# A change to a kernel

A Trainium2 kernel in raw Bass. Each change is traced through the code before it is run; then its result is given, and at the end why.

## The inputs

From the reference program:

~~~python
D_MODEL = 1024
BATCH = 1
SEQ = 1024
DEPTH = 2
CHUNK = 64
CONV_W = 4
EPS = 1e-6
F32 = jnp.float32
GDN_HEADS = 4
GDN_DK = 128
GDN_DV = 128
GDN_W = GDN_HEADS * GDN_DV
SSD_HEADS = 16
SSD_P = 64
SSD_N = 128
SSD_GROUPS = 2
SSD_W = SSD_HEADS * SSD_P
RET_HEADS = 4
RET_DK = 128
RET_DV = 128
RET_W = RET_HEADS * RET_DV
ROPE_BASE = 10000.0
MIX_W = GDN_W + SSD_W + RET_W
GDN_SIZES = [GDN_HEADS * GDN_DK, GDN_HEADS * GDN_DK, GDN_W, GDN_W, GDN_HEADS, GDN_HEADS]
SSD_SIZES = [SSD_W, SSD_GROUPS * SSD_N, SSD_GROUPS * SSD_N, SSD_W, SSD_HEADS]
RET_SIZES = [RET_HEADS * RET_DK, RET_HEADS * RET_DK, RET_W, RET_W]
IN_SIZES = GDN_SIZES + SSD_SIZES + RET_SIZES
N_IN = sum(IN_SIZES)
GDN_CONV_CH = 2 * GDN_HEADS * GDN_DK + GDN_W
SSD_CONV_CH = SSD_W + 2 * SSD_GROUPS * SSD_N
kernel_name = "hybrid_gdn_ssd_retention_parallel_groups"
_drawn_inputs = setup_inputs
def setup_inputs(seed: int = 0) -> dict:
    key = jax.random.key(seed)
    ks = jax.random.split(key, 16)
    nrm = jax.random.normal
    def inv_softplus_dt(k, shape):
        dt = jnp.exp(jax.random.uniform(k, shape, F32, np.log(1e-3), np.log(1e-1)))
        return dt + jnp.log(-jnp.expm1(-dt))
    return {
        "x": nrm(ks[0], (BATCH, SEQ, D_MODEL), F32),
        "pre_norm": 1.0 + 0.05 * nrm(ks[1], (DEPTH, D_MODEL), F32),
        "post_norm": 1.0 + 0.05 * nrm(ks[2], (DEPTH, D_MODEL), F32),
        "w_in": nrm(ks[3], (DEPTH, D_MODEL, N_IN), F32) * D_MODEL ** -0.5,
        "gdn_conv": nrm(ks[4], (DEPTH, CONV_W, GDN_CONV_CH), F32) * CONV_W ** -0.5,
        "gdn_A_log": jnp.log(jax.random.uniform(ks[5], (DEPTH, GDN_HEADS), F32, 1.0, 16.0)),
        "gdn_dt_bias": inv_softplus_dt(ks[6], (DEPTH, GDN_HEADS)),
        "gdn_norm": 1.0 + 0.05 * nrm(ks[7], (DEPTH, GDN_DV), F32),
        "ssd_conv": nrm(ks[8], (DEPTH, CONV_W, SSD_CONV_CH), F32) * CONV_W ** -0.5,
        "ssd_conv_b": 0.02 * nrm(ks[9], (DEPTH, SSD_CONV_CH), F32),
        "ssd_A_log": jnp.log(jax.random.uniform(ks[10], (DEPTH, SSD_HEADS), F32, 1.0, 16.0)),
        "ssd_dt_bias": inv_softplus_dt(ks[11], (DEPTH, SSD_HEADS)),
        "ssd_D": 1.0 + 0.1 * nrm(ks[12], (DEPTH, SSD_HEADS), F32),
        "ssd_norm": 1.0 + 0.05 * nrm(ks[13], (DEPTH, SSD_W), F32),
        "ret_norm": 1.0 + 0.05 * nrm(ks[14], (DEPTH, RET_DV), F32),
        "w_out": nrm(ks[15], (DEPTH, MIX_W, D_MODEL), F32) * MIX_W ** -0.5,
    }
def setup_inputs(seed=0):
    import zlib
    import numpy as np
    out = dict(_drawn_inputs(seed))
    spreads = {}
    factors = {'gdn_norm': 2.947, 'ret_norm': 3.054, 'ssd_conv_b': 3.076}
    for name, (base, spread) in spreads.items():
        noise = np.random.default_rng([zlib.crc32(name.encode()), seed]).standard_normal(out[name].shape)
        drawn = base * np.exp(spread * noise) if base else spread * noise
        out[name] = __import__('jax').numpy.asarray(drawn.astype(out[name].dtype))
    for name, factor in factors.items():
        out[name] = (out[name] * factor).astype(out[name].dtype)
    return out
~~~

## The kernel

This version passes the check below. Parts that the changes do not touch are left out, as marked.

~~~python
from contextlib import ExitStack
import numpy as np
import concourse.bass as bass
from concourse import mybir
ALU = mybir.AluOpType
ACT = mybir.ActivationFunctionType
F32 = mybir.dt.float32
F32R = mybir.dt.float32r
P = 128
D, SEQ, DEPTH = 1024, 1024, 2
HALF = 512
NT = HALF // P
KD = D // P
PARTS = DEPTH * SEQ // HALF
EPS = 1e-6
GH, SH, RH = 4, 16, 4
SG, SP = 2, 64
HG = SH // SG
DK = 128
NDEC = GH + SH
NSM = GH + NDEC
LEVELS = 7
TAPS = 4
GROUPS = 4
PC = 256
N_GDN_PC, N_GZ, N_BC, N_SZ, N_SX, N_RET = 6, 2, 2, 2, 2, 8
PIECES = ([("gz", 0)] + [("gdn", i) for i in range(4)] + [("gz", 1)] + [("gdn", i) for i in range(4, N_GDN_PC)]
# ... lines 28 to 30 left out
AT = {piece: i for i, piece in enumerate(PIECES)}
W_RING = 2
Q = KD
SBUF = 224 * 1024 - 1
UNITS = D // PC
SLOTS = 2
MIX_BANKS = (2, 3, 4, 5, 6)
LAM = [1.0 - 2.0 ** (-5.0 - h) for h in range(RH)]
C_ID, C_UP, C_LOW, C_ONE, C_PW = 0, 128, 256, 384, 512
C_PW2 = C_PW + 8
C_ZERO = C_PW2 + 8
C_LEV = C_ZERO + 4
C_DM = C_LEV + LEVELS * 128
C_QD = C_DM + RH * 128
C_KD = C_QD + RH * 128
C_END = C_KD + RH
ROPE = NT * (DK // 2 + DK)
Q_CONV, Q_BIAS, Q_PRE, Q_MIX = 0, 96, 108, 116
Q_END = Q_MIX + 16
R_A, R_DT, R_D, R_END = 0, NDEC, 2 * NDEC, 2 * NDEC + SH
def constants():
    c = np.zeros((P, C_END), np.float32)
    r = np.arange(P)
    c[:, C_ID:C_ID + P] = np.eye(P)
    c[:, C_UP:C_UP + P] = r[:, None] <= r[None, :]
    c[:, C_LOW:C_LOW + P] = r[:, None] > r[None, :]
    c[:, C_ONE:C_ONE + P] = 1.0
    for k in range(LEVELS):
        b = 1 << k
        same = (r[:, None] // (2 * b)) == (r[None, :] // (2 * b))
        upper = same & (r[:, None] // b % 2 == 0) & (r[None, :] // b % 2 == 1)
# ... lines 62 to 70 left out
    half = DK // 2
# ... lines 72 to 108 left out
def front_steps():
    out = []
    def add(step, *needs):
        out.append((step, needs))
# ... lines 113 to 120 left out
    for p in range(PARTS):
        for i, piece in enumerate(PIECES):
            for half in range(2):
# ... lines 124 to 148 left out
                        add(("small_turn", p))
                    if (i, half, q) == (2, 0, 3):
                        add(("small2", p))
                if (i, half) == (0, 1):
                    add(("small", p))
    return out
def make_plan():
    mix = [s for p in range(PARTS) for s in mixing_steps(p)]
    front = front_steps()
    plan, at, outs, tail = [], {}, [], []
    clock = {"pe": 0, "act": 0, "dve": 0, "pool": 0, "port": 0, "dma": 0, "table": None}
    def run(engine, work, *after, shared=False):
        begin = max([clock[engine], clock["port"] if shared else 0] + [at.get(e, 0) for e in after])
        clock[engine] = begin + work
        if shared:
            clock["port"] = begin + work - 100
        return clock[engine] + 60
    def act(work, *after, table=None):
        if table and table != clock["table"]:
            clock["table"] = table
            work += TABLE
        return run("act", work, *after)
    def dma(work, *after):
        return run("dma", work, *after) + 1700
    def load_piece(n, after=()):
        for half in range(2):
            at["w_in", n, half] = dma(MB if n // len(PIECES) % 2 else MB // 2, *after)
    def needs(step):
# ... lines 177 to 196 left out
        if k == "split_out":
            return [("raw", out_no(step))]
        if k in ("gdn_decay", "gdn_turn"):
            return [("small2", p) if k == "gdn_decay" else ("silu", 24 * p + 3 * r[0] + 2)]
        if k == "gdn_x0":
            return [("xt", p, r[0])]
        if k == "gdn_p":
# ... lines 204 to 222 left out
        if k == "x_turn":
            return [("silu", 24 * p + 19 + 4 * r[0])]
        if k == "ssd_l":
            return [("xt_ssd", p, *r)]
        if k == "ssd_exp":
            return [("ssd_diff", p, *r)]
        if k == "ssd_mask":
# ... lines 230 to 253 left out
    def play(step):
        k, p = step[:2]
        r = step[2:]
        after = needs(step)
        pe = lambda w: run("pe", w, *after, "banks")
        dve = lambda w, *e: run("dve", w, *e)
        both = lambda w, *e: run("dve", w, *e, shared=True)
        pool = lambda w, *e: run("pool", w, *e, shared=True)
        def mark(name, time):
            at[name] = time
        def put(name, time, engine, work):
            at["_"] = time
            at[name] = run(engine, work, "_")
# ... lines 267 to 286 left out
            mark("n", act(470, "n", table="exp"))
            mark(("small_turn", p), dve(4200, "n"))
        elif k == "small2":
            mark("n", pe(600))
            mark(("small2", p), act(620, "n", table="exp"))
        elif k == "proj":
            i, half, q = r
            n = len(PIECES) * p + i
            end = pe(SLICE)
# ... lines 296 to 331 left out
                    at["unit", u + 1] = dma(MB // 2, "n")
            mark(("acc", p, r[2]) if r[0] == GROUPS - 1 and r[1] == UNITS - 1 else "n", dve(640, "n"))
        elif k == "gdn_decay":
            mark("n", pe(4 * TURN))
            mark("n", dve(640, "n"))
            mark("n", both(640, "n"))
            mark("n", act(600, "n", table="exp"))
            mark(("et", p, r[0]), pool(1290, "n"))
        elif k == "gdn_turn":
            mark("n", pe(12 * TURN))
            mark("n", act(1100, "n"))
# ... lines 343 to 379 left out
            mark("n", pe(LINE) + 100)
            mark(("gdn_oo", p, r[0]), pe(LINE) + 100)
            mark(("state", p, *r), dve(300, "n"))
        elif k == "gdn_fin1":
            mark("n", dve(650, *after))
            both(650, "n")
            mark(("gdn_squares", p, r[0]), act(600, "n"))
        elif k in ("gdn_fin2", "ret_fin2"):
# ... lines 388 to 403 left out
                mark("n", pe(4 * TURN) + 100)
                mark(("xt_ssd", p, r[0], c), act(500, "n"))
        elif k == "ssd_l":
            mark("n", pe(8 * TURN))
            mark("x", both(600))
            pool(1050, "x")
            mark("n", dve(1250, "n"))
            mark(("ssd_diff", p, *r), both(700, "n"))
        elif k == "ssd_exp":
            mark(("ssd_exp", p, *r), act(1060, *after, table="exp"))
        elif k == "ssd_mask":
            mark(("ssd_lg", p, *r), both(1200, *after))
        elif k == "ssd_y":
            g, c = r
            mark("z", pe(4 * LINE))
            mark("y", pe(8 * LINE))
            mark("w", pe(4 * LINE))
            dve(640, "z")
            both(700)
            mark("x", pool(1050))
# ... lines 424 to 467 left out
    done, smalls = {("small", -1)}, -1
# ... lines 469 to 472 left out
    def bank_due(step):
        tags = [tag for pool, tag in bank_uses(step) if pool == "mix"]
        times = []
        for j, tag in enumerate(tags):
            n = len(held) + j - len(MIX_BANKS)
            if 0 <= n < len(held):
                times.append(at.get(("emptied", held[n]), FAR) - 440 * j)
        return max(times, default=0)
    def emit(step):
        plan.append(step)
        at["banks"] = bank_due(step)
        play(step)
        done.add(step)
        for pool, tag in bank_uses(step):
            if pool == "mix":
                held.append(tag)
                if (step[0], tag[-1]) != ("gdn_turn", "v"):
                    at["emptied", tag] = clock["act" if emptied_by_act(step, tag) else "dve"] + 60
        if step[0] == "gdn_x0":
            at["emptied", ("gdn_turn", *step[1:], "v")] = clock["dve"] + 60
        if step[0] == "split_small":
            nonlocal smalls
            smalls = step[1]
        for chain, s in side_steps(step):
            sides[chain].append(s)
        if step[0] == "out" and step[4] == NT // 2 - 1:
            p, u = divmod(out_no(step) + 1, GROUPS * UNITS)
            if p % 2 == 0 and p < PARTS:
                sides["unit"].append(("split_out", p, *divmod(u, UNITS)))
        if step[0] == "mix_turn":
            outs.extend(("out", *step[1:3], u, tp) for u in range(UNITS) for tp in range(NT // 2))
    def known(step):
        k, p = step[:2]
        r = step[2:]
        need = {"gdn_turn": lambda: half_after(p, AT["gdn", (3 * r[0] + 2) // 2], (3 * r[0] + 2) % 2),
                "gdn_decay": lambda: ("small2", p),
                "split_out": lambda: ("small2", p) if r == (0, 0) else None,
                "gdn_p": lambda: ("gdn_fin1", p, r[0] - 1) if r[1] == 1 and r[0] else None,
                "gdn_fin1": lambda: ("proj", p, AT["gz", r[0] // 2], 1, Q - 1),
# ... lines 512 to 525 left out
        return need is None or need in done
    def due(step):
        return max([at.get(e, 0) for e in needs(step)] + [bank_due(step)])
    mix_at = front_at = apart = 0
    while mix_at < len(mix) or front_at < len(front) or outs or turns or any(sides.values()):
# ... lines 531 to 540 left out
        step = mix[mix_at] if mix_at < len(mix) and known(mix[mix_at]) else None
# ... lines 542 to 546 left out
        wait = due(step) - now if step else OUT_WAIT + 1
        late = not front_needs and due(front[front_at][0]) > now + LATE
        stuck = any(n and n[0] not in ("split", "rescale") for n in front_needs) or front_at == len(front)
        unit = outs[0] if outs and ("small", smalls) in done and (outs[0][1] % 2 or ("split_out", *outs[0][1:4]) in done) else None
        if unit and due(unit) <= now + NEAR and (late or stuck or wait > OUT_WAIT and apart >= APART):
            emit(outs.pop(0))
            apart = 0
# ... lines 554 to 557 left out
        elif front_needs and front_needs[0] and front_needs[0][0] in ("split", "rescale"):
# ... lines 559 to 565 left out
    return plan
def emptied_by_act(step, tag):
    k = step[0]
    return (k in ("small", "small2", "gdn_x0", "x_turn") or k == "gdn_p" and tag != step
            or (k, tag[-1]) in (("gdn_turn", "q"), ("gdn_s", "q"), ("bc_turn", 0), ("ret_turn", "k")))
def half_after(p, i, half):
    return ("proj", p, i + half, 1 - half, Q - 1)
OUT_WAIT = 2500
LATE = 1000
SPLIT_FROM = 7
APART = 10
NEAR = 300
FAR = 1e12
SLICE, LINE, TURN, UNIT, TABLE, MB = 705, 224, 109, 24 * 119, 1283, 3200
TAIL = (PARTS * GROUPS - 1) * UNITS
def out_no(step):
    return (step[1] * GROUPS + step[2]) * UNITS + step[3]
def unit_split_no(u):
    return u - GROUPS * UNITS * ((u // (GROUPS * UNITS) + 1) // 2)
def split_no(n):
    return n - len(PIECES) * ((n // len(PIECES) + 1) // 2)
def loads_done(n):
    return sum(32 if m // len(PIECES) % 2 else 16 for m in range(n % W_RING, n + 1, W_RING))
def kept_done(n):
    return sum(32 for m in range(n % W_RING, n + 1, W_RING) if m // len(PIECES) % 2 == 0)
def slot_of(p, i, half):
    kind = PIECES[i][0]
    if kind == "gdn":
        return 10 * p + (2 * PIECES[i][1] + half) // 3
    if kind == "sx":
        return 10 * p + 4 + PIECES[i][1]
    if kind == "ret":
        return 10 * p + 6 + PIECES[i][1] // 2
    return None
def slot_reader(n):
    p, j = divmod(n, 10)
    if j < 4:
        return ("gdn_gram", p, j)
    if j < 6:
        return ("x_turn", p, j - 4)
    return ("ret_o", p, j - 6, NT - 1)
def gate_of(p, i):
    kind = PIECES[i][0]
    return {"gz": 4 * p, "sz": 4 * p + 1 + (PIECES[i][1] if kind == "sz" else 0), "ret": 4 * p + 3}.get(kind)
def frees(p, i, half):
    need = []
    n = slot_of(p, i, half)
    if n is not None and n >= SLOTS:
        need.append(slot_reader(n - SLOTS))
    g = gate_of(p, i)
    if g is not None and g >= 2:
        need.append(("mix_turn", (g - 2) // 4, (g - 2) % 4))
    if PIECES[i][0] == "bc" and p:
        need.append(("ssd_y", p - 1, SG - 1, NT - 1))
    return need
def no_state(step):
    return step[1] % 2 == 0 and step[3] == 0
def bank_uses(step):
    k = step[0]
    if k == "norm":
        return [("mix", (*step, j)) for j in range(2)]
    if k in ("small", "small_turn", "small2", "gdn_decay", "gdn_x0", "gdn_xx", "gdn_v"):
        return [("mix", step)]
    if k == "gdn_p":
        return [("mix", step)] + [("mix", (*step, "t"))] * (step[3] > 1)
# ... lines 631 to 645 left out
        return [("mix", (*step, j)) for j in range(2)]
    if k == "x_turn":
        return [("mix", (*step, c)) for c in range(NT)]
    if k == "ssd_l":
        return [("mix", (*step, j)) for j in range(2)]
    if k == "ssd_y":
        return [("mix", (*step, j)) for j in "zyw"]
    if k == "ret_turn":
# ... lines 654 to 659 left out
def hybrid_kernel(nc, x, w_in, w_small, w_out, cons, rope, pars, rows, post_norm, out):
# ... lines 661 to 668 left out
            counts[pool] += 1
    x1 = nc.dram_tensor("x_mid", (SEQ, D), F32, kind="Internal").ap()
    wo_split = nc.dram_tensor("wo_split", (GROUPS * UNITS, 2, P, 4 * PC), F32, kind="Internal").ap()
    w_split = nc.dram_tensor("w_split", (len(PIECES), 2, P, KD * PC), F32, kind="Internal").ap()
    with ExitStack() as ctx:
        def sb(name, *shape, dtype=F32):
            return ctx.enter_context(nc.sbuf_tensor(name, [P, *shape], dtype))
        def sem(name):
            return ctx.enter_context(nc.semaphore(name))
        ps = ctx.enter_context(nc.psum_tensor("ps", [P, 8, 512], F32))
        at = -(-(SBUF - nc.sbuf_bytes_remaining) // 32) * 32
# ... lines 680 to 685 left out
        con = sb("con", C_END)
# ... lines 687 to 705 left out
        dt = sb("dt", NT, NDEC)
        dg = sb("dg", NT, NDEC)
        dec = sb("dec", 3, NT, NDEC)
        cum = sb("cum", NT, NDEC)
        ss = sb("ss", 16)
        fss = sb("fss", NT)
        rs = sb("rs", 16)
# ... lines 713 to 717 left out
        et = sb("et", GH, NT, P)
# ... lines 719 to 723 left out
        flat = wk[:, :, :, :].rearrange("p a c n -> p (a c n)")
# ... lines 725 to 728 left out
        LGs = (flat[:, 4096:5120], flat[:, 5120:6144])
# ... lines 730 to 736 left out
        smT = flat[0:NSM, 2560:3072]
        small = flat[:, 3072:3072 + NT * NSM].rearrange("p (t n) -> p t n", t=NT)
        rot = raw[:, 0, 0:512]
        filled = [sem(f"filled{b}") for b in range(8)]
        emptied = [sem(f"emptied{b}") for b in range(8)]
        loaded = sem("consts_loaded")
        w_in_sem = [[sem(f"piece_loaded{i}_{j}") for j in range(2)] for i in range(W_RING)]
# ... lines 744 to 749 left out
        last_in = [sem(f"x_last_loaded{i}") for i in range(NT)]
        pars_in, later = sem("pars_loaded"), sem("later_consts_loaded")
        xf_in = sem("xf_loaded")
        x_stored = [sem(f"x_stored{t}") for t in range(NT)]
        rope_in, post_in = sem("rope_loaded"), sem("post_loaded")
        act_step, dve_step, pool_step = sem("act_step"), sem("dve_step"), sem("pool_step")
        names = ["nega_ready", "x_squares", "x_rstd", "x_normed", "sm_abs", "sm_exp", "sm_beta_exp", "sm_decays",
                 "conv_begun", "conv_done", "silu_done", "gdn_k_squares", "gdn_sums", "gdn_rstd", "gdn_diff", "gdn_exp", "gdn_et", "gdn_xt", "gdn_kq", "o_gated",
                 "gdn_used", "o_squares", "o_mean", "o_rstd", "o_mixed", "ssd_diff", "ssd_exp", "ssd_lg", "ssd_xdt", "ssd_xw", "ssd_xd",
                 "ssd_state", "ssd_ygated", "ssd_squares", "ssd_chunk_squares", "ssd_mean", "ssd_rstd", "ssd_mixed", "ret_rot", "ret_sum", "ret_kd",
                 "gdn_state", "ret_state", "f_squares", "f_rstd", "f_done",
                 "states_clear", "w_hi_ready", "w_lo_ready", "wsm_hi_ready", "wsm_lo_ready",
                 "wo_hi_ready", "wo_lo_ready", "mix_hi"]
        S = {n: sem(n) for n in names}
        ident = con[:, C_ID:C_ID + P]
        upper = con[:, C_UP:C_UP + P]
        lower = con[:, C_LOW:C_LOW + P]
        ones = con[:, C_ONE:C_ONE + P]
        pw = con[:, C_PW:C_PW + 8]
        pw2 = con[:, C_PW2:C_PW2 + 8]
        def bank(tag):
            return ps[:, bank_of[tag], :]
        def bank4(tag, n=NT):
            return bank(tag).rearrange("p (c n) -> p c n", c=n)
        def wait_filled(eng, tag):
            eng.wait_ge(filled[bank_of[tag]], use_of[tag] + 1)
        def wait_emptied(eng, tag):
            eng.wait_ge(emptied[bank_of[tag]], use_of[tag] + 1)
        def empty(ins, tag):
            ins.then_inc(emptied[bank_of[tag]], 1)
        def over_rows(a, n=NT):
            return a.unsqueeze(1).broadcast_to([P, n, a.shape[1]])
        def over_cols(a, m=P):
            return a.unsqueeze(2).broadcast_to([P, a.shape[1], m])
# ... lines 784 to 797 left out
        where = {s: i for i, s in enumerate(plan)}
        units, loads = [], []
# ... lines 800 to 832 left out
        for p in range(PARTS):
            loads.append((where["mix_turn", p, 2], p, ("post", p)))
            loads.append((where["gdn_decay", p, 0], p, ("rope", p)))
        loads.append((-3, PARTS, ("later", 0)))
        loads.sort()
        block = ctx.enter_context(nc.Block())
        def ssd_before(s):
            m = NT * (SG * s[1] + s[2]) + s[3] - 1
            return ("ssd_y", m // (NT * SG), m // NT % SG, m % NT)
        def slot_wait(eng, n):
            if n is None or n < SLOTS:
                return
            r = slot_reader(n - SLOTS)
            if r[0] == "gdn_gram":
                wait_filled(eng, (*r, 1))
                eng.wait_ge(S["gdn_kq"], GH * r[1] + r[2] + 1)
            elif r[0] == "x_turn":
                wait_filled(eng, (*r, NT - 1))
            else:
                wait_filled(eng, r)
        def gate_wait(eng, G):
            if G >= 2:
                wait_filled(eng, ("mix_turn", (G - 2) // 4, (G - 2) % 4, NT - 1))
        def x_rows(p, t):
            r = (p % 2) * HALF + t * P
            return (x if p < 2 else x1)[r:r + P, :]
        def tail_parts(u):
            at = (slice(None), u // 2, slice(u % 2 * 4 * PC, (u % 2 + 1) * 4 * PC))
            return w_hi[at], w_lo[at]
        def kept_units(n):
            return sum(units[m][0] == "out" and units[m][1] % 2 == 0 for m in range(n % 2, n + 1, 2))
        @block.sync
        def _(sp):
            for _, n, key in loads:
# ... lines 867 to 893 left out
                    if p:
                        sp.wait_ge(S["ret_sum"], 2 * RH * p)
                    sp.dma_start(rp[:], rope[p % 2]).then_inc(rope_in, 16)
                elif kind == "store":
                    t = key[2]
                    sp.wait_ge(S["f_done"], NT * p + t + 1)
                    r = (p % 2) * HALF + t * P
# ... lines 901 to 949 left out
        def loaded_unit(eng, u):
            n = unit_no[u]
            eng.wait_ge(wo_in[n % 2], 16 * (n // 2 + 1))
        def wsm_parts(p):
            r, n = unit_no["small", p] % 2, KD * NSM
            return wo[:, r, 0:n], wo_parts[:, r, 0:n], wo_parts[:, r, n:2 * n]
        @block.tensor
        def _(pe):
            last_use = {}
            def opened(tag):
                if use_of[tag]:
                    pe.wait_ge(emptied[bank_of[tag]], use_of[tag])
                return bank(tag)
            def close(ins, tag):
                ins.then_inc(filled[bank_of[tag]], 1)
            def mm(o, a, b, start=True, stop=True):
                return nc.tensor.matmul(o, a, b, start=start, stop=stop)
            def turn(o, a):
                return nc.tensor.transpose(o, a, ident)
            pe.wait_ge(loaded, 16)
            for s in plan:
# ... lines 971 to 995 left out
                elif k == "small2":
                    pe.wait_ge(S["sm_decays"], p + 1)
                    b = opened(s)
                    n = NT * NDEC
                    for j, m in enumerate((upper, lower, ones)):
                        i = mm(b[:, j * n:(j + 1) * n], m, dg[:].rearrange("p t n -> p (t n)"))
                    close(i, s)
                elif k == "proj":
# ... lines 1004 to 1055 left out
                            mm(o, m_hi, lo[:, kk, :], False, False)
                            i = mm(o, m_lo, hi[:, kk, :], False, kk == 3)
                    close(i, s)
                elif k == "gdn_decay":
                    h = s[2]
                    wait_emptied(pe, ("small2", p))
                    b = opened(s)
                    for c in range(NT):
                        i = turn(b[:, c * P:(c + 1) * P], cum[:, c, h:h + 1].broadcast_to([P, P]))
                    close(i, s)
                elif k == "gdn_turn":
                    h = s[2]
                    n = 10 * p + h
                    pe.wait_ge(S["silu_done"], 24 * p + 3 * h + 3)
                    for name in "kqv":
                        j = "qkv".index(name)
# ... lines 1072 to 1147 left out
                elif k == "mix_turn":
                    G = 4 * p + s[2]
# ... lines 1150 to 1172 left out
                elif k == "x_turn":
# ... lines 1174 to 1176 left out
                    for c in range(NT):
                        tag = (*s, c)
                        b = opened(tag)
                        for j in range(4):
                            i = turn(b[:, j * P:(j + 1) * P], slot[:, n % SLOTS, j * HALF + c * P:j * HALF + (c + 1) * P])
                        close(i, tag)
                elif k == "ssd_l":
                    g, c = s[2:]
                    for j in range(2):
                        tag = (*s, j)
                        b = opened(tag)
                        for hh in range(4):
                            h = GH + HG * g + 4 * j + hh
                            i = turn(b[:, hh * P:(hh + 1) * P], cum[:, c, h:h + 1].broadcast_to([P, P]))
                        close(i, tag)
                elif k == "ssd_y":
                    g, c = s[2:]
# ... lines 1194 to 1204 left out
                    LG = LGs[m % 2]
# ... lines 1206 to 1254 left out
        def _(dve):
            n_step = [0]
            def chain(ins):
                n_step[0] += 1
                ins.then_inc(dve_step, 1)
                dve.wait_ge(dve_step, n_step[0])
            tt, ts, stt = nc.vector.tensor_tensor, nc.vector.tensor_scalar, nc.vector.scalar_tensor_tensor
            def clear_states():
                nc.vector.memset(st_s[:].rearrange("p a b -> p (a b)"), 0.0).then_inc(S["states_clear"], 1)
            def mean_eps(src, dst, width, name):
                ts(dst, src, 1.0 / width, EPS, ALU.mult, ALU.add).then_inc(S[name], 1)
            def masked_gram(m, c):
                dve.wait_ge(S["ssd_exp"], m + 1)
                L3 = LGs[m % 2].rearrange("p (h n) -> p h n", h=HG)
                tt(L3, L3, over_rows(gT[:, c, :], HG), ALU.mult).then_inc(S["ssd_lg"], 1)
# ... lines 1270 to 1274 left out
            for s in plan:
# ... lines 1276 to 1363 left out
                        dve.sem_inc(S["ret_rot"], 1)
                elif k == "gdn_decay":
                    h = s[2]
                    wait_filled(dve, s)
                    empty(tt(et[:, h], bank4(s), over_cols(cum[:, :, h]), ALU.subtract), s)
                    wait_emptied(dve, s)
                    ts(et[:, h], et[:, h], 0.0, None, ALU.min).then_inc(S["gdn_diff"], 1)
                elif k == "gdn_turn":
                    h = s[2]
                    n = GH * p + h
# ... lines 1374 to 1386 left out
                    chain(nc.vector.tensor_reduce(gss[:, 4:8], junk[:, 0, :].rearrange("p (c n) -> p c n", c=NT),
                                                  mybir.AxisListType.X, ALU.add))
                    ts(gss[:, 4:8], gss[:, 4:8], EPS, None, ALU.add).then_inc(S["gdn_sums"], 1)
                    tag = (*s, "k")
                    empty(tt(kdc, bank4(tag), over_cols(dec[:, 1, :, h]), ALU.mult), tag)
                elif k == "gdn_gram":
                    h = s[2]
                    n = GH * p + h
                    own = sc[:, n % 2]
                    if n == 0:
                        dve.wait_ge(later, 16 * DEPTH)
                    dve.wait_ge(S["gdn_et"], n + 1)
                    tag = (*s, 0)
                    wait_filled(dve, tag)
                    for c in range(NT):
# ... lines 1402 to 1533 left out
                elif k == "ssd_y":
                    g, c = s[2:]
                    m = NT * (SG * p + g) + c
                    G = 4 * p + 1 + g
# ... lines 1538 to 1565 left out
                elif k == "ssd_l":
# ... lines 1567 to 1573 left out
                        dve.wait_ge(S["ssd_xw"], m - 1)
                        wait_filled(dve, (*ssd_before(ssd_before(s)), "y"))
                    tt(v8(xdt[m % 2]), v8(xt[:, c, :]), per_head(dt[:, c, heads]), ALU.mult).then_inc(S["ssd_xdt"], 1)
                    for j in range(2):
                        tag = (*s, j)
                        wait_filled(dve, tag)
                        own = slice(GH + HG * g + 4 * j, GH + HG * g + 4 * j + 4)
                        empty(tt(LGs[m % 2][:, j * 512:(j + 1) * 512].rearrange("p (h n) -> p h n", h=4), bank4(tag),
                                 over_cols(cum[:, c, own]), ALU.subtract), tag)
                    wait_emptied(dve, tag)
                    ts(LGs[m % 2], LGs[m % 2], 0.0, None, ALU.min).then_inc(S["ssd_diff"], 1)
                elif k == "ssd_mask":
                    g, c = s[2:]
# ... lines 1587 to 1620 left out
        def _(act):
            A = nc.scalar.activation
            n_step = [0]
            def chain(ins):
                n_step[0] += 1
                ins.then_inc(act_step, 1)
                act.wait_ge(act_step, n_step[0])
            silu_at = None
            junk_read = []
            def square_into_junk(read_by):
                if junk_read:
                    act.wait_ge(*junk_read.pop())
                junk_read.append(read_by)
# ... lines 1634 to 1637 left out
            for s in plan:
# ... lines 1639 to 1645 left out
                    A(junk[:].rearrange("p a b -> p (a b)"), x_tile(n), ACT.Square, accum_out=xss[:, 2 * (n % 2):2 * (n % 2) + 1]).then_inc(S["x_squares"], 1)
# ... lines 1647 to 1649 left out
                    A(x_tile(n), x_tile(n), ACT.Copy, scale=xrs[:, n % 2:n % 2 + 1]).then_inc(S["x_normed"], 1)
# ... lines 1651 to 1690 left out
                elif k == "split_small":
                    loaded_unit(act, ("small", p))
                    w, _, hi = wsm_parts(p)
                    A(hi, w, ACT.Copy).then_inc(S["wsm_hi_ready"], 1)
                elif k == "small2":
                    wait_filled(act, s)
                    A(cum[:].rearrange("p t n -> p (t n)"), bank(s)[:, 0:NT * NDEC], ACT.Copy)
                    empty(A(dec[:].rearrange("p j t n -> p (j t n)"), bank(s)[:, 0:3 * NT * NDEC], ACT.Exp), s)
                elif k == "proj" and s[4] == Q - 1:
                    i, half = s[2], s[3]
                    tag = s[:4]
# ... lines 1702 to 1726 left out
                    elif kind in ("gz", "sz"):
                        j = PIECES[i][-1]
                        G = gate_of(p, i)
# ... lines 1730 to 1732 left out
                    elif PIECES[i][1] % 2:
                        h = PIECES[i][1] // 2
                        G = gate_of(p, i)
# ... lines 1736 to 1799 left out
                elif k == "ssd_exp":
                    g, c = s[2:]
                    m = NT * (SG * p + g) + c
                    LG = LGs[m % 2]
                    act.wait_ge(S["ssd_diff"], m + 1)
                    A(LG, LG, ACT.Exp).then_inc(S["ssd_exp"], 1)
                elif k == "ssd_norm1":
                    n = SG * p + s[2]
                    G = 4 * p + 1 + s[2]
# ... lines 1809 to 1815 left out
                elif k == "ssd_norm3":
                    n = SG * p + s[2]
                    G = 4 * p + 1 + s[2]
# ... lines 1819 to 1844 left out
        def _(pool):
            tt, ts = nc.gpsimd.tensor_tensor, nc.gpsimd.tensor_scalar
            n_step = [0]
            def chain(ins):
                n_step[0] += 1
                ins.then_inc(pool_step, 1)
                pool.wait_ge(pool_step, n_step[0])
            pool.wait_ge(loaded, 16)
            for s in plan:
                k, p = s[0], s[1]
                if k == "scale":
# ... lines 1856 to 1859 left out
                    if n > 1:
                        pool.wait_ge(S["x_normed"], n - 1)
                    tt(xrs[:, r:r + 1], xss[:, 2 * r + 1:2 * r + 2], pw[:, 0:1], ALU.pow).then_inc(S["x_rstd"], 1)
                elif k == "gdn_decay":
                    h = s[2]
                    pool.wait_ge(S["gdn_exp"], GH * p + h + 1)
                    tt(et[:, h], et[:, h], over_rows(upper), ALU.mult).then_inc(S["gdn_et"], 1)
                elif k == "gdn_turn":
                    n = GH * p + s[2]
                    pool.wait_ge(S["gdn_sums"], n + 1)
                    if n:
                        wait_emptied(pool, ("gdn_turn", (n - 1) // GH, (n - 1) % GH, "v"))
# ... lines 1872 to 1881 left out
                    nc.gpsimd.tensor_copy(qr.rearrange("p c n -> p (c n)"), own[:, 0:HALF]).then_inc(S["gdn_kq"], 1)
# ... lines 1883 to 1934 left out
def kernel(**inputs):
# ... lines 1936 to 1939 left out
    at = np.cumsum([0, 512, 512, 512, 512, 4, 4, 1024, 256, 256, 1024, 16, 512, 512, 512, 512])
# ... lines 1941 to 1972 left out
    args = [nc.dram_tensor(k, v.shape, mybir.dt.from_np(v.dtype), kind="ExternalInput").ap() for k, v in arrays.items()]
    out = nc.dram_tensor("out_0", (SEQ, D), F32, kind="ExternalOutput").ap()
# ... lines 1975 to 1978 left out
~~~

## The check

Each version is built for the chip and then run in the instruction-level simulator with its race detector on. The run must end, and the outputs must be finite and agree with the reference within bounds. A version can fail by a data race, a semaphore race, a deadlock, NaN or inf, wrong values, a read of memory that it has not written, or a refusal by the build. The simulator fills memory that was never written with NaN and refuses most reads of bytes that still belong to an earlier tile.

## Change 1, to the kernel above

~~~diff
--- before.py
+++ after.py
@@ -36,7 +36,7 @@
 SLOTS = 2
 MIX_BANKS = (2, 3, 4, 5, 6)
 LAM = [1.0 - 2.0 ** (-5.0 - h) for h in range(RH)]
-C_ID, C_UP, C_LOW, C_ONE, C_PW = 0, 128, 256, 384, 512
+C_ID, C_UP, C_HIDE, C_ONE, C_PW = 0, 128, 256, 384, 512
 C_PW2 = C_PW + 8
 C_ZERO = C_PW2 + 8
 C_LEV = C_ZERO + 4
@@ -53,7 +53,7 @@
     r = np.arange(P)
     c[:, C_ID:C_ID + P] = np.eye(P)
     c[:, C_UP:C_UP + P] = r[:, None] <= r[None, :]
-    c[:, C_LOW:C_LOW + P] = r[:, None] > r[None, :]
+    c[:, C_HIDE:C_HIDE + P] = np.where(r[:, None] > r[None, :], -1e30, 0.0)
     c[:, C_ONE:C_ONE + P] = 1.0
     for k in range(LEVELS):
         b = 1 << k
@@ -149,6 +149,8 @@
                         add(("small_turn", p))
                     if (i, half, q) == (2, 0, 3):
                         add(("small2", p))
+                    if (i, half, q) == (2, 0, 6):
+                        add(("cum_turn", p))
                 if (i, half) == (0, 1):
                     add(("small", p))
     return out
@@ -197,7 +199,9 @@
         if k == "split_out":
             return [("raw", out_no(step))]
         if k in ("gdn_decay", "gdn_turn"):
-            return [("small2", p) if k == "gdn_decay" else ("silu", 24 * p + 3 * r[0] + 2)]
+            return [("et_in", p) if k == "gdn_decay" else ("silu", 24 * p + 3 * r[0] + 2)]
+        if k == "cum_turn":
+            return [("small2", p)]
         if k == "gdn_x0":
             return [("xt", p, r[0])]
         if k == "gdn_p":
@@ -223,7 +227,7 @@
         if k == "x_turn":
             return [("silu", 24 * p + 19 + 4 * r[0])]
         if k == "ssd_l":
-            return [("xt_ssd", p, *r)]
+            return [("xt_ssd", p, *r), ("lg_in", p, *r)]
         if k == "ssd_exp":
             return [("ssd_diff", p, *r)]
         if k == "ssd_mask":
@@ -287,8 +291,15 @@
             mark("n", act(470, "n", table="exp"))
             mark(("small_turn", p), dve(4200, "n"))
         elif k == "small2":
-            mark("n", pe(600))
+            mark("n", pe(500))
+            mark("n", act(250, "n"))
+            mark("n", dve(250, "n"))
             mark(("small2", p), act(620, "n", table="exp"))
+        elif k == "cum_turn":
+            mark("n", pe(TURN))
+            mark("n", act(350, "n"))
+            mark("n", dma(100, "n"))
+            mark(("et_in", p), dma(MB, "n"))
         elif k == "proj":
             i, half, q = r
             n = len(PIECES) * p + i
@@ -332,11 +343,8 @@
                     at["unit", u + 1] = dma(MB // 2, "n")
             mark(("acc", p, r[2]) if r[0] == GROUPS - 1 and r[1] == UNITS - 1 else "n", dve(640, "n"))
         elif k == "gdn_decay":
-            mark("n", pe(4 * TURN))
-            mark("n", dve(640, "n"))
-            mark("n", both(640, "n"))
-            mark("n", act(600, "n", table="exp"))
-            mark(("et", p, r[0]), pool(1290, "n"))
+            mark("n", dve(1040, *after))
+            mark(("et", p, r[0]), act(600, "n", table="exp"))
         elif k == "gdn_turn":
             mark("n", pe(12 * TURN))
             mark("n", act(1100, "n"))
@@ -380,6 +388,9 @@
             mark("n", pe(LINE) + 100)
             mark(("gdn_oo", p, r[0]), pe(LINE) + 100)
             mark(("state", p, *r), dve(300, "n"))
+            if r == (GH - 1, NT - 1):
+                for c in range(2):
+                    at["lg_in", p, 0, c] = dma(MB // 2, ("gdn_oo", p, r[0]))
         elif k == "gdn_fin1":
             mark("n", dve(650, *after))
             both(650, "n")
@@ -404,10 +415,9 @@
                 mark("n", pe(4 * TURN) + 100)
                 mark(("xt_ssd", p, r[0], c), act(500, "n"))
         elif k == "ssd_l":
-            mark("n", pe(8 * TURN))
-            mark("x", both(600))
+            mark("x", both(600, *after))
             pool(1050, "x")
-            mark("n", dve(1250, "n"))
+            mark("n", dve(1250))
             mark(("ssd_diff", p, *r), both(700, "n"))
         elif k == "ssd_exp":
             mark(("ssd_exp", p, *r), act(1060, *after, table="exp"))
@@ -417,6 +427,8 @@
             g, c = r
             mark("z", pe(4 * LINE))
             mark("y", pe(8 * LINE))
+            if NT * g + c + 2 < NT * SG:
+                at["lg_in", p, (NT * g + c + 2) // NT, (c + 2) % NT] = dma(MB // 2, "y")
             mark("w", pe(4 * LINE))
             dve(640, "z")
             both(700)
@@ -505,7 +517,7 @@
         k, p = step[:2]
         r = step[2:]
         need = {"gdn_turn": lambda: half_after(p, AT["gdn", (3 * r[0] + 2) // 2], (3 * r[0] + 2) % 2),
-                "gdn_decay": lambda: ("small2", p),
+                "gdn_decay": lambda: ("cum_turn", p),
                 "split_out": lambda: ("small2", p) if r == (0, 0) else None,
                 "gdn_p": lambda: ("gdn_fin1", p, r[0] - 1) if r[1] == 1 and r[0] else None,
                 "gdn_fin1": lambda: ("proj", p, AT["gz", r[0] // 2], 1, Q - 1),
@@ -547,7 +559,7 @@
         wait = due(step) - now if step else OUT_WAIT + 1
         late = not front_needs and due(front[front_at][0]) > now + LATE
         stuck = any(n and n[0] not in ("split", "rescale") for n in front_needs) or front_at == len(front)
-        unit = outs[0] if outs and ("small", smalls) in done and (outs[0][1] % 2 or ("split_out", *outs[0][1:4]) in done) else None
+        unit = outs[0] if outs and ("small", smalls) in done and (outs[0][2] or not outs[0][1] or ("final", outs[0][1] - 1, NT - 1) in done) and (outs[0][1] % 2 or ("split_out", *outs[0][1:4]) in done) else None
         if unit and due(unit) <= now + NEAR and (late or stuck or wait > OUT_WAIT and apart >= APART):
             emit(outs.pop(0))
             apart = 0
@@ -566,7 +578,7 @@
     return plan
 def emptied_by_act(step, tag):
     k = step[0]
-    return (k in ("small", "small2", "gdn_x0", "x_turn") or k == "gdn_p" and tag != step
+    return (k in ("small", "small2", "cum_turn", "gdn_x0", "x_turn") or k == "gdn_p" and tag != step
             or (k, tag[-1]) in (("gdn_turn", "q"), ("gdn_s", "q"), ("bc_turn", 0), ("ret_turn", "k")))
 def half_after(p, i, half):
     return ("proj", p, i + half, 1 - half, Q - 1)
@@ -624,7 +636,7 @@
     k = step[0]
     if k == "norm":
         return [("mix", (*step, j)) for j in range(2)]
-    if k in ("small", "small_turn", "small2", "gdn_decay", "gdn_x0", "gdn_xx", "gdn_v"):
+    if k in ("small", "small_turn", "small2", "cum_turn", "gdn_x0", "gdn_xx", "gdn_v"):
         return [("mix", step)]
     if k == "gdn_p":
         return [("mix", step)] + [("mix", (*step, "t"))] * (step[3] > 1)
@@ -646,8 +658,6 @@
         return [("mix", (*step, j)) for j in range(2)]
     if k == "x_turn":
         return [("mix", (*step, c)) for c in range(NT)]
-    if k == "ssd_l":
-        return [("mix", (*step, j)) for j in range(2)]
     if k == "ssd_y":
         return [("mix", (*step, j)) for j in "zyw"]
     if k == "ret_turn":
@@ -669,6 +679,7 @@
             counts[pool] += 1
     x1 = nc.dram_tensor("x_mid", (SEQ, D), F32, kind="Internal").ap()
     wo_split = nc.dram_tensor("wo_split", (GROUPS * UNITS, 2, P, 4 * PC), F32, kind="Internal").ap()
+    cum_rows = nc.dram_tensor("cum_rows", (PARTS, NT * NDEC, P), F32, kind="Internal").ap()
     w_split = nc.dram_tensor("w_split", (len(PIECES), 2, P, KD * PC), F32, kind="Internal").ap()
     with ExitStack() as ctx:
         def sb(name, *shape, dtype=F32):
@@ -706,7 +717,7 @@
         dt = sb("dt", NT, NDEC)
         dg = sb("dg", NT, NDEC)
         dec = sb("dec", 3, NT, NDEC)
-        cum = sb("cum", NT, NDEC)
+        cum = sb("cum", NT * NDEC)
         ss = sb("ss", 16)
         fss = sb("fss", NT)
         rs = sb("rs", 16)
@@ -737,6 +748,9 @@
         smT = flat[0:NSM, 2560:3072]
         small = flat[:, 3072:3072 + NT * NSM].rearrange("p (t n) -> p t n", t=NT)
         rot = raw[:, 0, 0:512]
+        cum_t = flat[0:NT * NDEC, 2560:2560 + P]
+        cum_g = cum[:, 0:GH * NT].rearrange("p (h c) -> p h c", h=GH)
+        cum_s = cum[:, GH * NT:].rearrange("p (c n) -> p c n", c=NT)
         filled = [sem(f"filled{b}") for b in range(8)]
         emptied = [sem(f"emptied{b}") for b in range(8)]
         loaded = sem("consts_loaded")
@@ -750,11 +764,13 @@
         last_in = [sem(f"x_last_loaded{i}") for i in range(NT)]
         pars_in, later = sem("pars_loaded"), sem("later_consts_loaded")
         xf_in = sem("xf_loaded")
+        cum_stored, et_in = sem("cum_rows_stored"), sem("gdn_rows_loaded")
+        lg_in = [sem(f"ssd_rows_loaded{i}") for i in range(2)]
         x_stored = [sem(f"x_stored{t}") for t in range(NT)]
         rope_in, post_in = sem("rope_loaded"), sem("post_loaded")
         act_step, dve_step, pool_step = sem("act_step"), sem("dve_step"), sem("pool_step")
-        names = ["nega_ready", "x_squares", "x_rstd", "x_normed", "sm_abs", "sm_exp", "sm_beta_exp", "sm_decays",
-                 "conv_begun", "conv_done", "silu_done", "gdn_k_squares", "gdn_sums", "gdn_rstd", "gdn_diff", "gdn_exp", "gdn_et", "gdn_xt", "gdn_kq", "o_gated",
+        names = ["nega_ready", "x_squares", "x_rstd", "x_normed", "sm_abs", "sm_exp", "sm_beta_exp", "sm_decays", "cum_ready", "suffix_ready",
+                 "conv_begun", "conv_done", "silu_done", "gdn_k_squares", "gdn_sums", "gdn_rstd", "gdn_diff", "gdn_exp", "gdn_xt", "gdn_kq", "o_gated",
                  "gdn_used", "o_squares", "o_mean", "o_rstd", "o_mixed", "ssd_diff", "ssd_exp", "ssd_lg", "ssd_xdt", "ssd_xw", "ssd_xd",
                  "ssd_state", "ssd_ygated", "ssd_squares", "ssd_chunk_squares", "ssd_mean", "ssd_rstd", "ssd_mixed", "ret_rot", "ret_sum", "ret_kd",
                  "gdn_state", "ret_state", "f_squares", "f_rstd", "f_done",
@@ -763,7 +779,7 @@
         S = {n: sem(n) for n in names}
         ident = con[:, C_ID:C_ID + P]
         upper = con[:, C_UP:C_UP + P]
-        lower = con[:, C_LOW:C_LOW + P]
+        hide = con[:, C_HIDE:C_HIDE + P]
         ones = con[:, C_ONE:C_ONE + P]
         pw = con[:, C_PW:C_PW + 8]
         pw2 = con[:, C_PW2:C_PW2 + 8]
@@ -833,6 +849,12 @@
         for p in range(PARTS):
             loads.append((where["mix_turn", p, 2], p, ("post", p)))
             loads.append((where["gdn_decay", p, 0], p, ("rope", p)))
+            loads.append((where["cum_turn", p], p, ("cum_store", p)))
+            loads.append((max(where["cum_turn", p], where["ssd_y", p - 1, SG - 1, NT - 1] if p else 0), p, ("et_rows", p)))
+            for g in range(SG):
+                for c in range(NT):
+                    m = NT * g + c
+                    loads.append((where[("ssd_y", p, (m - 2) // NT, (m - 2) % NT) if m >= 2 else ("gdn_o", p, GH - 1, NT - 1)], m, ("lg_rows", p, g, c)))
         loads.append((-3, PARTS, ("later", 0)))
         loads.sort()
         block = ctx.enter_context(nc.Block())
@@ -894,6 +916,26 @@
                     if p:
                         sp.wait_ge(S["ret_sum"], 2 * RH * p)
                     sp.dma_start(rp[:], rope[p % 2]).then_inc(rope_in, 16)
+                elif kind == "cum_store":
+                    wait_emptied(sp, ("cum_turn", p))
+                    sp.dma_start(cum_rows[p], cum_t).then_inc(cum_stored, 16)
+                elif kind == "et_rows":
+                    sp.wait_ge(cum_stored, 16 * (p + 1))
+                    if p:
+                        wait_filled(sp, ("ssd_y", p - 1, SG - 1, NT - 1, "w"))
+                        sp.wait_ge(S["ssd_ygated"], NT * SG * p)
+                    sp.dma_start(et[:].rearrange("p h c n -> p (h c n)"),
+                                 cum_rows[p, 0:NT * GH, :].rearrange("r n -> (r n)").partition_broadcast(P)).then_inc(et_in, 16)
+                elif kind == "lg_rows":
+                    g, c = key[2:]
+                    if n >= 2:
+                        wait_filled(sp, ("ssd_y", p, (n - 2) // NT, (n - 2) % NT, "y"))
+                    else:
+                        wait_filled(sp, ("gdn_oo", p, GH - 1))
+                        if n == 0:
+                            sp.wait_ge(cum_stored, 16 * (p + 1))
+                    r0 = NT * GH + SH * c + HG * g
+                    sp.dma_start(LGs[n % 2], cum_rows[p, r0:r0 + HG, :].rearrange("r n -> (r n)").partition_broadcast(P)).then_inc(lg_in[n % 2], 16)
                 elif kind == "store":
                     t = key[2]
                     sp.wait_ge(S["f_done"], NT * p + t + 1)
@@ -997,7 +1039,7 @@
                     pe.wait_ge(S["sm_decays"], p + 1)
                     b = opened(s)
                     n = NT * NDEC
-                    for j, m in enumerate((upper, lower, ones)):
+                    for j, m in enumerate((upper, ones)):
                         i = mm(b[:, j * n:(j + 1) * n], m, dg[:].rearrange("p t n -> p (t n)"))
                     close(i, s)
                 elif k == "proj":
@@ -1056,13 +1098,10 @@
                             mm(o, m_hi, lo[:, kk, :], False, False)
                             i = mm(o, m_lo, hi[:, kk, :], False, kk == 3)
                     close(i, s)
-                elif k == "gdn_decay":
-                    h = s[2]
+                elif k == "cum_turn":
                     wait_emptied(pe, ("small2", p))
                     b = opened(s)
-                    for c in range(NT):
-                        i = turn(b[:, c * P:(c + 1) * P], cum[:, c, h:h + 1].broadcast_to([P, P]))
-                    close(i, s)
+                    close(turn(b[0:NT * NDEC, 0:P], cum[:]), s)
                 elif k == "gdn_turn":
                     h = s[2]
                     n = 10 * p + h
@@ -1179,15 +1218,6 @@
                         b = opened(tag)
                         for j in range(4):
                             i = turn(b[:, j * P:(j + 1) * P], slot[:, n % SLOTS, j * HALF + c * P:j * HALF + (c + 1) * P])
-                        close(i, tag)
-                elif k == "ssd_l":
-                    g, c = s[2:]
-                    for j in range(2):
-                        tag = (*s, j)
-                        b = opened(tag)
-                        for hh in range(4):
-                            h = GH + HG * g + 4 * j + hh
-                            i = turn(b[:, hh * P:(hh + 1) * P], cum[:, c, h:h + 1].broadcast_to([P, P]))
                         close(i, tag)
                 elif k == "ssd_y":
                     g, c = s[2:]
@@ -1364,10 +1394,18 @@
                         dve.sem_inc(S["ret_rot"], 1)
                 elif k == "gdn_decay":
                     h = s[2]
+                    dve.wait_ge(et_in, 16 * (p + 1))
+                    wait_emptied(dve, ("small2", p))
+                    for c in range(NT):
+                        ins = stt(et[:, h, c, :], et[:, h, c, :], cum_g[:, h, c:c + 1], hide, ALU.subtract, ALU.add)
+                    ins.then_inc(S["gdn_diff"], 1)
+                elif k == "small2":
+                    n = NT * NDEC
+                    dve.wait_ge(S["cum_ready"], p + 1)
                     wait_filled(dve, s)
-                    empty(tt(et[:, h], bank4(s), over_cols(cum[:, :, h]), ALU.subtract), s)
-                    wait_emptied(dve, s)
-                    ts(et[:, h], et[:, h], 0.0, None, ALU.min).then_inc(S["gdn_diff"], 1)
+                    total = bank(s)[:, n:2 * n].rearrange("p (t n) -> p t n", t=NT)
+                    tt(dec[:, 1, :, 0:GH], total[:, :, 0:GH], cum_g.rearrange("p h c -> p c h"), ALU.subtract)
+                    tt(dec[:, 1, :, GH:], total[:, :, GH:], cum_s, ALU.subtract).then_inc(S["suffix_ready"], 1)
                 elif k == "gdn_turn":
                     h = s[2]
                     n = GH * p + h
@@ -1388,6 +1426,8 @@
                                                   mybir.AxisListType.X, ALU.add))
                     ts(gss[:, 4:8], gss[:, 4:8], EPS, None, ALU.add).then_inc(S["gdn_sums"], 1)
                     tag = (*s, "k")
+                    if h == 0:
+                        dve.wait_ge(cum_stored, 16 * (p + 1))
                     empty(tt(kdc, bank4(tag), over_cols(dec[:, 1, :, h]), ALU.mult), tag)
                 elif k == "gdn_gram":
                     h = s[2]
@@ -1395,7 +1435,7 @@
                     own = sc[:, n % 2]
                     if n == 0:
                         dve.wait_ge(later, 16 * DEPTH)
-                    dve.wait_ge(S["gdn_et"], n + 1)
+                    dve.wait_ge(S["gdn_exp"], n + 1)
                     tag = (*s, 0)
                     wait_filled(dve, tag)
                     for c in range(NT):
@@ -1574,13 +1614,9 @@
                         dve.wait_ge(S["ssd_xw"], m - 1)
                         wait_filled(dve, (*ssd_before(ssd_before(s)), "y"))
                     tt(v8(xdt[m % 2]), v8(xt[:, c, :]), per_head(dt[:, c, heads]), ALU.mult).then_inc(S["ssd_xdt"], 1)
-                    for j in range(2):
-                        tag = (*s, j)
-                        wait_filled(dve, tag)
-                        own = slice(GH + HG * g + 4 * j, GH + HG * g + 4 * j + 4)
-                        empty(tt(LGs[m % 2][:, j * 512:(j + 1) * 512].rearrange("p (h n) -> p h n", h=4), bank4(tag),
-                                 over_cols(cum[:, c, own]), ALU.subtract), tag)
-                    wait_emptied(dve, tag)
+                    dve.wait_ge(lg_in[m % 2], 16 * (m // 2 + 1))
+                    L3 = LGs[m % 2].rearrange("p (h n) -> p h n", h=HG)
+                    chain(tt(L3, L3, over_cols(cum_s[:, c, HG * g:HG * (g + 1)]), ALU.subtract))
                     ts(LGs[m % 2], LGs[m % 2], 0.0, None, ALU.min).then_inc(S["ssd_diff"], 1)
                 elif k == "ssd_mask":
                     g, c = s[2:]
@@ -1694,8 +1730,16 @@
                     A(hi, w, ACT.Copy).then_inc(S["wsm_hi_ready"], 1)
                 elif k == "small2":
                     wait_filled(act, s)
-                    A(cum[:].rearrange("p t n -> p (t n)"), bank(s)[:, 0:NT * NDEC], ACT.Copy)
-                    empty(A(dec[:].rearrange("p j t n -> p (j t n)"), bank(s)[:, 0:3 * NT * NDEC], ACT.Exp), s)
+                    n = NT * NDEC
+                    sums = bank(s)[:, 0:n].rearrange("p (t n) -> p t n", t=NT)
+                    A(cum_g, sums[:, :, 0:GH].rearrange("p c h -> p h c"), ACT.Copy)
+                    A(cum_s, sums[:, :, GH:], ACT.Copy).then_inc(S["cum_ready"], 1)
+                    A(dec[:, 0::2].rearrange("p j t n -> p j (t n)"), bank(s)[:, 0:2 * n].rearrange("p (j n) -> p j n", j=2), ACT.Exp)
+                    act.wait_ge(S["suffix_ready"], p + 1)
+                    empty(A(dec[:, 1], dec[:, 1], ACT.Exp), s)
+                elif k == "cum_turn":
+                    wait_filled(act, s)
+                    empty(A(cum_t, bank(s)[0:NT * NDEC, 0:P], ACT.Copy), s)
                 elif k == "proj" and s[4] == Q - 1:
                     i, half = s[2], s[3]
                     tag = s[:4]
@@ -1860,10 +1904,6 @@
                     if n > 1:
                         pool.wait_ge(S["x_normed"], n - 1)
                     tt(xrs[:, r:r + 1], xss[:, 2 * r + 1:2 * r + 2], pw[:, 0:1], ALU.pow).then_inc(S["x_rstd"], 1)
-                elif k == "gdn_decay":
-                    h = s[2]
-                    pool.wait_ge(S["gdn_exp"], GH * p + h + 1)
-                    tt(et[:, h], et[:, h], over_rows(upper), ALU.mult).then_inc(S["gdn_et"], 1)
                 elif k == "gdn_turn":
                     n = GH * p + s[2]
                     pool.wait_ge(S["gdn_sums"], n + 1)
~~~

### Trace

1. The diff, hunk by hunk.
- `C_LOW` becomes `C_HIDE`: -1e30 where row > column, else 0; `lower` becomes `hide`.
- `front_steps` adds `cum_turn` at (2, 0, 6). `needs`, `play`, `known` and the `unit` condition alter the plan order only.
- `bank_uses`, `emptied_by_act`: `cum_turn` takes a mix bank; `gdn_decay` and `ssd_l` take none.
- New DRAM `cum_rows` (4, 80, 128). `cum` becomes flat, [128, 80], with views `cum_g` (columns 0:16) and `cum_s` (16:80). `cum_t` is `flat[0:80, 2560:2688]`.
- New semaphores `cum_stored`, `et_in`, `lg_in[0..1]`, `cum_ready`, `suffix_ready`; `gdn_et` goes.
- SP: `cum_store`, `et_rows`, `lg_rows` DMAs.
- PE: `small2` has two matmuls; one transpose in `cum_turn`; the `gdn_decay` and `ssd_l` transposes go.
- DVE: new `gdn_decay`, new `small2`, a `cum_stored` condition in `gdn_turn`, `gdn_gram` on `gdn_exp`, `ssd_l` on `lg_in`.
- ACT: new `small2`, new `cum_turn`. Pool: `gdn_decay` goes.

2. Values in `small2`. n = NT·NDEC = 4·20 = 80. PE writes prefix sums to columns 0:80 and totals to 80:160. The second `start=True` clears bits only, so columns 0:80 keep their data. `dec[:, 0::2]` takes j = 0 (prefix) and j = 2 (total), as before. The old `dec[:, 1]` was the Exp of the sum over rows > column, and that sum equals total minus the inclusive prefix. DVE forms exactly that, and the layouts `p c h` and `p c n` match `total`.

3. Do two engines use the `small2` bank at once? ACT, p = 0:
- `wait_filled(act, s)`
- A1 `A(cum_g, sums[:, :, 0:GH]...)` reads the bank.
- A2 `A(cum_s, sums[:, :, GH:], ACT.Copy).then_inc(S["cum_ready"], 1)` reads the bank; `cum_ready` becomes 1.
- A3 `A(dec[:, 0::2]..., bank(s)[:, 0:2 * n]..., ACT.Exp)` reads columns 0:160 on all 128 partitions. It carries no increment.
- `act.wait_ge(S["suffix_ready"], p + 1)`, then A4 on `dec[:, 1]`.

DVE, p = 0:
- `dve.wait_ge(S["cum_ready"], p + 1)` and `wait_filled(dve, s)`.
- D1 and D2 read `total = bank(s)[:, n:2 * n]`, columns 80:160, all 128 partitions. D2 raises `suffix_ready`.

D1 and D2 are ordered after A2 and before A4. A3 lies between A2 and A4 on ACT. DVE does not depend on A3, since `cum_ready` is raised one instruction earlier. A3 does not depend on DVE, since the `suffix_ready` condition stands after it. So A2's completion releases D1 while nothing holds A3 back, and both read one bank in all four quadrants.

The Trainium skill, "PSUM — Partial Sum Buffer", states that two engines on the same bank and quadrant at once raise `PSUM_COLLISION`, a ScalarE read against a VectorE read included, with colliding readers mostly getting wrong data. In the old code ACT was the only printed reader of this bank. The conflict is new, and the missing order holds for p = 0, 1, 2 and 3 alike, whatever the plan. Finding: an unordered PSUM bank conflict between A3 and D1/D2.

4. Is `cum_g` ordered for D1? A1 writes it, and `cum_ready` hangs on A2, the next instruction. The same PSUM page calls the ScalarE queue strict FIFO, and the increment fires on A2's completion. This is taken as covered, with less certainty than a direct increment. Release of the bank: `empty` on A4 follows `suffix_ready`, so D1 and D2 have finished before PE reuses it. A4's read of `dec[:, 1]` is covered by that same condition.

5. `cum_turn`. PE has `wait_emptied(pe, ("small2", p))`, so `cum` is written. The transpose of [128, 80] goes to `b[0:80, 0:128]`, fp32, start partition 0, inside one bank. ACT copies it to `cum_t` after `wait_filled`. `cum_t` overlaps `smT = flat[0:24, 2560:3072]`. The readers of `smT` for part p are left out; `small2` depends on `sm_decays`, which by its name comes after them. Against the next part's `smT` write, the read by `cum_store` is guarded only through `dve.wait_ge(cum_stored, 16 * (p + 1))` in `gdn_turn`, h = 0. Whether that reaches ACT's write, and what else aliases `flat` there, depends on lines left out. The point stays open.

6. `cum_store` and `et_rows`. `cum_stored` counts 16, 32, 48, 64. `et_rows` requires 16(p+1) on SP before the next store is issued, so one store is in flight at a time. Sort order: for p = 0 both entries have key (`where["cum_turn", 0]`, 0), and "cum_store" sorts before "et_rows". Rows 0:16 of `cum_rows[p]` are (h, c), 16·128 = 2048 elements, which matches `et` as (h c n). Earlier users of `et` in part p−1 are guarded by the `ssd_y` "w" fill and `ssd_ygated` ≥ 8p; other aliases of `et` are not printed.

7. `gdn_decay` on DVE. `et[p, n] = cum[n] − cum[p] + hide[p, n]`. For p > n the sum is about -1e30, and Exp saturates to 0, the value `upper` gave before. For p ≤ n the difference of decreasing sums is ≤ 0, so the dropped `min` is not needed. The two SBUF inputs and the pointer scalar all start at partition 0. The four `stt` write disjoint slices. `gdn_diff` and `gdn_exp` still count one per head: 1 to 16. `gdn_gram` on `gdn_exp` ≥ n+1 follows ACT's exp, whose lines are left out.

8. `lg_rows`. Row offset `r0 = 16 + 16c + 8g` matches `cum_s` columns; the last, c = 3, g = 1, is 72:80. In `loads` the index is local, m = 0 to 7; on DVE m is global. Eight per part is even, so parity agrees. `lg_in[0]` gets four DMAs per part: global m = 0 needs 16, m = 10 needs 96 (sixth on slot 0), m = 31 needs 256 on slot 1 (sixteenth). Local m ≥ 2 is issued after the "y" fill of m−2, the PE reader of `LGs[m % 2]`. For m < 2 the guard is the `gdn_oo` fill of head 3; whether DVE or ACT still use `flat[:, 4096:6144]` then is not visible. How `p` is unpacked from `key` is also left out.

9. Removed blocks. PE `ssd_l` had no condition on `cum`; its bank waits go with the banks. Pool's `gdn_decay` took its wait on `gdn_exp` and its increment of `gdn_et` with it; `gdn_gram` now waits on `gdn_exp` (step 7). In DVE `ssd_l`, `chain` orders the subtract before the `min`. SP now blocks on fills of later steps, but each load is sorted at that step's plan position, so no cycle shows in the printed lines.

10. Weighing. First and certain on every schedule: step 3, ACT's A3 and DVE's D1/D2 reading the `small2` bank with no semaphore between them, met in part 0 before any new DMA runs. Possible and later: aliasing of `cum_t`, `et` and `LGs` with unprinted users (steps 5, 6, 8), which would be races as well. Values and semaphore counts check out. The forecast is a data race, reported as a PSUM bank conflict.

Verdict before the run: it fails with a data race (chance of passing: 14 in 100).

### Result

The version failed with a data race.

~~~text
PsumBankConflict: PSUM bank conflict (core 0): DVE READ(ps) and the earlier Activation READ(ps) both use PSUM bank 2, partitions 0-31, and nothing orders them: the earlier instruction is Activation instruction #43 and engine DVE is only synchronized with Activation instructions through #42.
Prior Instruction I-23915 : ACT Activation out=[dt.float32@dec_set:[[240, 128], [160, 2], [1, 80]]] in=[dt.float32@ps_set+1024:[[4096, 128], [1, 160]], 0, 1, 0] func=ActivationFunctionType.Exp 
Current Instruction I-18424 : DVE TensorTensor wait:S[filled2]>=3 out=[dt.float32@dec_set+80:[[240, 128], [20, 4], [1, 4]]] in=[dt.float32@ps_set+1104:[[4096, 128], [20, 4], [1, 4]], dt.float32@cum_set:[[80, 128], [1, 4], [4, 4]]] op=AluOpType.subtract 
~~~

## Trying a fix

Step 3 found this: Activation #43 is its A3, the Exp over 160 columns of bank 2, and the DVE TensorTensor is D1. `cum_ready` on A2 synchronizes DVE only through #42. The increment has to sit on A3, ACT's last read of that bank.

~~~diff
--- before.py
+++ after.py
@@ -1734,6 +1734,6 @@
                     sums = bank(s)[:, 0:n].rearrange("p (t n) -> p t n", t=NT)
                     A(cum_g, sums[:, :, 0:GH].rearrange("p c h -> p h c"), ACT.Copy)
-                    A(cum_s, sums[:, :, GH:], ACT.Copy).then_inc(S["cum_ready"], 1)
-                    A(dec[:, 0::2].rearrange("p j t n -> p j (t n)"), bank(s)[:, 0:2 * n].rearrange("p (j n) -> p j n", j=2), ACT.Exp)
+                    A(cum_s, sums[:, :, GH:], ACT.Copy)
+                    A(dec[:, 0::2].rearrange("p j t n -> p j (t n)"), bank(s)[:, 0:2 * n].rearrange("p (j n) -> p j n", j=2), ACT.Exp).then_inc(S["cum_ready"], 1)
                     act.wait_ge(S["suffix_ready"], p + 1)
                     empty(A(dec[:, 1], dec[:, 1], ACT.Exp), s)
~~~

With the increment on A3, D1 and D2 follow all three ACT reads of the bank, and A4 touches only `dec[:, 1]` after `suffix_ready`. The copies into `cum` precede A3 in ACT's queue. `cum_ready` still rises once per part, and no cycle arises, since A3 waits for nothing from DVE. The remaining risk is a hidden race in the reuse of `cum_t`, `et` or `LGs`, whose other users are partly left out; passing is more likely than not. Chance of passing: 76 in 100.

The patched version passed the check.

The run confirms the order on the simulator; the patched version was not run on a chip. The patch cures the fault: D1 and D2 now start after A3, and the change stays whole. "The increment has to sit on A3" is too strong: a second semaphore, raised by A3 and awaited before D1, would give the same order. No second printed place shows the slip.

## Why change 1 failed

The rule comes from the Trainium skill, "PSUM — Partial Sum Buffer": two engines may not use one bank and quadrant at once, reads against reads included. The original kernel was protected because ACT was the bank's only printed reader.

A chip could be harmed too: by that page, reads that overlap in time raise `PSUM_COLLISION` and mostly return wrong data (not run on a chip).

The trace in hindsight. Step 3 decided it, and it holds: it named the pair, the columns (0:160 against 80:160) and the gap after `cum_ready`. Step 5's "only" is too strong: SP waits on `cum_stored` before `et_rows`, and DVE's `gdn_decay` waits on `et_in`, so the printed code holds a second path for that order.

Steps 5, 6 and 8 rested on left-out lines (aliases of `cum_t`, `et`, `LGs`; unpacking of `p`), as did step 7 for ACT's exp, and step 5 inferred an order from the name `sm_decays`. The patched version keeps those lines unchanged, and it still covers `cum_g` by a later ACT increment, as step 4 accepted. Its pass settles these doubts and the value and count checks for the simulator, not for the chip.

To carry over. When a change adds a second engine as reader of a PSUM bank, check that every access by the first engine to the same bank and quadrant is ordered either before or after the new read. A semaphore raised by an earlier instruction does not cover an access that comes after it and waits for nothing from the second engine; two reads of one bank and quadrant also conflict.
